# A change to a kernel

A Trainium2 kernel in raw Bass. Each change is traced through the code before it is run; then its result is given, and at the end why.

## The inputs

From the reference program:

~~~python
D_MODEL = 1024
BATCH = 1
SEQ = 1024
DEPTH = 1
D_SSM = D_MODEL
SSM_GROUP = 16
N_SSM_GROUPS = D_SSM // SSM_GROUP
SSM_STATE = 64
DT_MIN = 1e-3
DT_MAX = 1e-1
D_CONV = D_MODEL
CONV_WIDTH = 31
D_FF = ((8 * D_MODEL // 3 + 127) // 128) * 128
FFN_RESIDUAL_SCALE = 0.5
D_IN_PROJ = D_SSM + 2 * D_CONV + 2 * D_MODEL
RMS_EPS = 1e-6
LN_EPS = 1e-5
kernel_name = "macaron_s5_conformer_gated_hybrid"
~~~

The reference program's inputs, by name, type and shape:

~~~text
x: float32 [1, 1024, 1024]
norm_ffn1_g: float32 [1, 1024]
w_ffn1_up: float32 [1, 1024, 5632]
w_ffn1_down: float32 [1, 2816, 1024]
norm_mix_g: float32 [1, 1024]
w_in: float32 [1, 1024, 5120]
ssm_a_re: float32 [1, 64, 64]
ssm_a_im: float32 [1, 64, 64]
ssm_log_dt: float32 [1, 64]
ssm_b_re: float32 [1, 64, 64, 16]
ssm_b_im: float32 [1, 64, 64, 16]
ssm_c_re: float32 [1, 64, 16, 64]
ssm_c_im: float32 [1, 64, 16, 64]
ssm_d: float32 [1, 1024]
w_ssm_glu: float32 [1, 1024, 2048]
conv_dw_w: float32 [1, 31, 1, 1024]
conv_dw_b: float32 [1, 1024]
conv_ln_g: float32 [1, 1024]
conv_ln_b: float32 [1, 1024]
w_conv_pw: float32 [1, 1024, 1024]
w_out: float32 [1, 1024, 1024]
norm_ffn2_g: float32 [1, 1024]
w_ffn2_up: float32 [1, 1024, 5632]
w_ffn2_down: float32 [1, 2816, 1024]
norm_final_g: float32 [1024]
~~~

## The kernel

This version passes the check below. Parts that the changes do not touch are left out, as marked.

~~~python
from collections import namedtuple
from contextlib import ExitStack
import math
import numpy as np
import concourse.bass as bass
from concourse import mybir
from concourse.alu_op_type import AluOpType as ALU
F32 = mybir.dt.float32
F32R = mybir.dt.float32r
I32 = mybir.dt.int32
ACT = mybir.ActivationFunctionType
P = 128
D = 1024
L = 1024
KT = D // P
DFF = ((8 * D // 3 + 127) // 128) * 128
FT = DFF // P
FI = FT // 2
HW = 512
J = 8
C = L // J
SG = 16
NS = 64
NG = D // SG
GQ = P // SG
PR = GQ // 2
NP = NG // 2
# ... lines 28 to 35 left out
RSQRT_SEED = 1597463007.0
RING = 4
Proj = namedtuple("Proj", "steps z0 a0 p0 used0")
# ... lines 39 to 47 stand in the diff
C_S16, C_12, C_S167, C_22, C_ACT2, C_21, C_ACT1 = range(1, 8)
def step_at(S, p, t):
    g, i = t if isinstance(t, tuple) else (0, t)
    z = S.z0 + p * S.steps + i
    return g * 4 + z, g + z // RING, z % RING
# ... lines 53 to 69 left out
class Count:
    def __init__(self, sem):
        self.sem, self.n = sem, 0
    def up(self, ins, by=1):
# ... lines 74 to 76 left out
def build(nc, x, norm_ffn1_g, w_ffn1_up, w_ffn1_down, norm_mix_g, w_in, ssm_a_re, ssm_a_im, ssm_log_dt,
# ... lines 78 to 87 left out
    def sem(name):
        return ctx.enter_context(nc.semaphore(name))
    def sems(name, n):
        return [sem(f"{name}{i}") for i in range(n)]
    def scratch(name, shape):
        return nc.dram_tensor(name, shape, F32).ap()
    d_x = scratch("d_x", [J, P, D])
# ... lines 95 to 100 stand in the diff
    d_conv = scratch("d_conv", [KT, P, L])
    d_ga = scratch("d_ga", [KT, P, L])
    d_gb = scratch("d_gb", [KT, P, L])
    d_ma = scratch("d_ma", [KT, P, L])
    XT = sb("XT", [P, KT, L])
# ... lines 106 to 115 left out
    G = [sb(f"G{h}", [P, HW]) for h in range(2)]
    TAB = sb("TAB", [P, T_ALL])
    RT = sb("RT", [P, 2, PR, P])
    S = sb("S", [P, 2, PR, C + 1])
    TMP = sb("TMP", [P, 3, HW])
# ... lines 121 to 153 left out
    EE = tf[:, E0:E0 + 14 * NP].rearrange("p (a e r) -> p a e r", a=2, e=7)
# ... lines 155 to 160 left out
    bbq = tf[:, Q0:Q0 + 2 * PR * SG].rearrange("p (a r i) -> p a r i", a=2, i=SG)
    Q0 += 2 * PR * SG
    ctq = tf[:, Q0:Q0 + 2 * PR * SG].rearrange("p (a r i) -> p a r i", a=2, i=SG)
# ... lines 164 to 178 left out
    LS = [rt[:, 0:HW], rt[:, HW:L]]
# ... lines 180 to 215 left out
    PU = [[ctx.enter_context(nc.psum_tensor(f"PU{h}{s}", [P, HW], F32)) for s in range(2)] for h in range(2)]
    PD = [ctx.enter_context(nc.psum_tensor(f"PD{b}", [P, HW], F32)) for b in range(4)]
    PUf = [PU[0][0], PU[0][1], PU[1][0], PU[1][1]]
    R_MIX = N1
    R_GLU = R_MIX + 2 * KT
    R_PW = R_GLU + KT
    R_FFN2 = R_PW + KT // 2
# ... lines 223 to 225 left out
    gu_full, gu_free = sems("gu_full", 2), sems("gu_free", 2)
    g_ready = sems("g_ready", 2)
# ... lines 228 to 231 left out
    gain_ld, gain_tr = sem("gain_ld"), sem("gain_tr")
    rd_raw, ra_raw = sems("rd_raw", RING), sems("ra_raw", RING)
    rd_hi, rd_lo, ra_hi, ra_lo = sem("rd_hi"), sem("rd_lo"), sem("ra_hi"), sem("ra_lo")
    act_saved = sems("act_saved", 2)
    rw = sems("rw", 4)
    u_add, u_hi, u_lo, u_prod, u_c = sem("u_add"), sem("u_hi"), sem("u_lo"), sem("u_prod"), sem("u_c")
    u_s1, u_s5, u_g1, u_g2 = sem("u_s1"), sem("u_s5"), sem("u_g1"), sem("u_g2")
    t_add, t_hi, t_lo = sem("t_add"), sem("t_hi"), sem("t_lo")
    r_used, dn_full = sem("r_used"), sem("dn_full")
    xr_ld, x_add, x_st = sem("xr_ld"), sem("x_add"), sem("x_st")
    row_ld, row_bc, row_tr, par_in, vec_in = sem("row_ld"), sem("row_bc"), sem("row_tr"), sem("par_in"), sem("vec_in")
    c_ld, c_tr, c_in, b_ld = sem("c_ld"), sem("c_tr"), sem("c_in"), sem("b_ld")
# ... lines 244 to 249 stand in the diff
    def norm_at(name, key, value):
        return norm[key], NORM_BASE[name][key] + value
    FIN_STEPS = 12
    RS_STEPS = {"nf1": 11, "nmx": 12, "nf2": 12}
    GAIN = {"nf1": 0, "nmx": 1, "nf2": 2}
    m = {k: sem("m_" + k) for k in (
# ... lines 256 to 258 left out
    l = {k: sem("l_" + k) for k in (
        "ld_early ld macc vacc sum_in mean cen chain sq var sig ln_sig aff").split()}
    b_ = {k: sem("b_" + k) for k in (
# ... lines 262 to 264 left out
    cols = lambda w: w[0].rearrange("(k p) n -> p k n", p=P)
    x_rows = x[0].rearrange("(c j) d -> j c d", j=J)
    out_rows = out[0].rearrange("(c j) d -> j c d", j=J)
    hs = [slice(0, HW), slice(HW, L)]
# ... lines 269 to 274 left out
    def wait(eng, sem_, value):
        if not isinstance(value, int) or value > 0:
            eng.wait_ge(sem_, value)
    def alone(eng):
        eng.sem_inc(passed, 1)
    def proj_phase(eng, S, p, step, behind={}):
        def one(t):
            step(S, p, t)
            if t in behind:
                behind[t]()
        for t in range(RING):
            one(t)
        last = RING
        if S.steps > 2 * RING:
            last = 12 if p == 2 else 20
            with eng.Fori(1, last // RING) as g:
                for i in range(RING):
                    step(S, p, (g, i))
        for t in range(last, S.steps):
            one(t)
    @block.sync
    def _(sp):
        for j in range(4):
            sp.dma_start(XT[:, j, :], x_rows[j]).then_inc(x_ld[j], 16)
        def load_pair(src, col0, col1, raw_free):
            if raw_free is not None:
                sp.wait_ge(w_lo, raw_free)
            sp.dma_start(Wraw[:, 0], src[:, :, bass.ds(col0, P)]).then_inc(w_raw, 16)
            sp.dma_start(Wraw[:, 1], src[:, :, bass.ds(col1, P)]).then_inc(w_raw, 16)
# ... lines 304 to 310 left out
        def load_step(S, p, t):
            n, turn, slot = step_at(S, p, t)
            h, dh = divmod(p, 2)
            w = {FFN1: w_ffn1_down, OUTP: w_out, FFN2: w_ffn2_down}[S][0]
            if S is not FFN1 or p or t not in range(RING):
                sp.wait_ge(rd_lo, n - (RING - 1))
                alone(sp)
            sp.dma_start(raw_d(S, slot), rows_of(w, t, P)[:, hs[dh]]).then_inc(rd_raw[slot], 16)
            if S.a0 is not None:
                if S is not FFN1 or p or t not in range(RING):
                    sp.wait_ge(ra_lo, n - (S.z0 - S.a0 + RING - 1))
# ... lines 322 to 333 stand in the diff
        def store_rows(S, h, dst):
            for j in range(4):
                sp.wait_ge(x_add, 4 * (S.p0 + 2 * h + 1) + j + 1)
                sp.dma_start(dst[4 * h + j], xo(S, h, j)).then_inc(x_st, 16)
        def load_blocks(up, p, q, first, which):
            for i, after in which:
                s, kh = divmod(i, 2)
                col = (p + 2) * P + s * DFF if isinstance(p, int) else p * P + (2 * P + s * DFF)
                if not first:
                    sp.wait_ge(u_lo, q * 7 + (POS[after] - 7))
                    alone(sp)
                sp.dma_start(Wraw[:, s, 4 * kh:4 * kh + 4, :], up[:, 4 * kh:4 * kh + 4, bass.ds(col, P)]).then_inc(rw[i], 16)
        BLK = {"A11": (0, 6), "A12": (1, 3), "A21": (2, 7), "A22": (3, 4)}
        def store_half(r, q, h):
            sp.wait_ge(u_c, q * 7 + (C_ACT2 if h else C_ACT1))
            alone(sp)
            f = r + 2
            sp.dma_start(d_act[f][:, hs[h]] if isinstance(r, int)
                         else d_act[bass.ds(f, 1)].rearrange("a p n -> (a p) n")[:, hs[h]], G[h][:, :]).then_inc(act_saved[h], 16)
        def fast_loads(S, up, r0):
            up, q0 = cols(up), UBASE[S]
            for r in range(2):
                if r == 0:
                    sp.wait_ge(w_lo, r0 + 2)
                    load_blocks(up, 0, q0, True, list(BLK.values()))
                for p in range(2):
                    sp.wait_ge(gu_free[p], r0 + r + 1)
                    sp.dma_start(d_act[p][:, hs[r]], G[r][:, :]).then_inc(act_saved[r], 16)
            load_blocks(up, 1, q0 + 1, False, list(BLK.values()))
            with sp.Fori(0, NSP - 2) as r:
                load_blocks(up, r + 2, r + (q0 + 2), False, [BLK["A11"], BLK["A12"]])
                store_half(r, r + q0, 1)
                load_blocks(up, r + 2, r + (q0 + 2), False, [BLK["A21"]])
                store_half(r, r + q0, 0)
# ... lines 368 to 385 stand in the diff
            load_pair(wi, q * P + (1 + 2 * s) * D, q * P + (2 + 2 * s) * D, r)
        def mix_unit(q):
# ... lines 388 to 411 stand in the diff
        def y_roundtrip(q):
            sp.wait_ge(m["y_sb"], q * 2 + 2)
            dst = d_y.rearrange("(g o) (t c) -> t o g c", g=GQ, t=J)
            for t in range(J):
                sp.dma_start(dst[t], UY[t * SG:(t + 1) * SG, :].rearrange("p (g c) -> p g c", g=GQ))\
# ... lines 417 to 419 left out
            wait(sp, m["gelu_saved"], q * 16)
# ... lines 421 to 504 left out
        def glu_io(p, between=lambda: None):
# ... lines 506 to 553 left out
        for p in range(4):
            proj_phase(sp, OUTP, p, lambda S, p, t: None if p == 0 and t < RING else load_step(S, p, t),
                       {0: {6: residuals}, 2: {3: lambda: store_rows(OUTP, 0, d_x2)}}.get(p, {}))
        store_rows(OUTP, 1, d_x2)
        fast_loads(FFN2, w_ffn2_up, R_FFN2)
        sp.wait_ge(act_saved[0], 16 * (FT + RING))
        for t in range(RING):
# ... lines 561 to 572 stand in the diff
                    sp.wait_ge(b_["fin_out6"], 1)
                else:
# ... lines 575 to 582 stand in the diff
        sp.wait_ge(m["y_saved"], 16 * J * KT)
    @block.gpsimd
    def _(pool):
        g = nc.gpsimd
        g.memset(ones[:, :], 1.0 / D).then_inc(const, 1)
# ... lines 588 to 592 left out
        def step(ins):
            nonlocal n
            ins.then_inc(tab_chain, 1)
            n += 1
            pool.wait_ge(tab_chain, n)
# ... lines 598 to 610 left out
        for dst, src in small:
# ... lines 612 to 627 left out
        big = [TAB[:, i * NP * SG:(i + 1) * NP * SG].rearrange("p (r i) -> p r i", i=SG) for i in range(4)]
        step(g.tensor_tensor(big[0], Bb[:, 0], fr, ALU.mult))
        step(g.tensor_tensor(big[1], Bb[:, 1], fi, ALU.mult))
        step(g.tensor_tensor(big[2], Bb[:, 1], fr, ALU.mult))
# ... lines 632 to 639 stand in the diff
                nonlocal n
                ins.then_inc(tab_chain, 1)
                n += 1
                pool.wait_ge(tab_chain, q * PER + (base + n))
                if n in (17, 18, 19):
                    alone(pool)
            r4 = slice(q * PR, (q + 1) * PR) if isinstance(q, int) else bass.ds(q * PR, PR)
            qstep(g.tensor_copy(pwq, PW[:, :, :, r4]))
            qstep(g.tensor_copy(eeq, EE[:, :, :, r4]))
            qstep(g.tensor_copy(bbq, Bb[:, :, r4, :]))
            qstep(g.tensor_copy(ctq, CT[:, :, r4, :]))
            wait(pool, tab_saved, q * 16)
            qstep(g.tensor_copy(M8q, M8[:, r4]))
            pw_ = [[pwq[:, a, 0:nt, :].rearrange("p t r -> p r t").unsqueeze(3).to_broadcast([P, PR, nt, SG])
                    for a in range(2)] for nt in (J, J + 1)]
            def table(view, nt):
                return [view[:, a].rearrange("p r (t i) -> p r t i", i=SG) for a in range(2)]
# ... lines 657 to 663 stand in the diff
            qstep(g.tensor_tensor(ba[0], ba[0], sc, ALU.subtract))
# ... lines 665 to 683 stand in the diff
                c0, s0 = co[:, :, 0:w], si[:, :, 0:w]
                c2, s2 = co[:, :, w:2 * w], si[:, :, w:2 * w]
                qstep(g.tensor_tensor(c2, c0, c1, ALU.mult))
                qstep(g.tensor_tensor(t1, s0, s1, ALU.mult))
# ... lines 688 to 692 left out
            pool.dma_start(d_tab[bass.ds(q, 1)].rearrange("a p n -> (a p) n"), TAB[:, :]).then_inc(tab_saved, 16)
# ... lines 694 to 714 left out
    def _(pe):
        mm, tr = nc.tensor.matmul, nc.tensor.transpose
# ... lines 717 to 732 left out
        def params():
# ... lines 734 to 754 left out
        def proj_step(S, p, t, js=range(4), done=True):
# ... lines 756 to 761 left out
            for j in js:
                o_ = BANKS[p % 2][j][:, :]
                if S.a0 is None:
                    hi, lo = [b[:, t, h * HW + j * P:h * HW + (j + 1) * P] for b in (Hhi, Hlo)]
                else:
                    hi, lo = [at4(b, slot)[:, j * P:(j + 1) * P] for b in (af, alf)]
# ... lines 768 to 772 left out
                if last:
                    mm_last.then_inc(dn_full, 1)
            if done and not last:
                mm_last.then_inc(r_used, 1)
        def bank_wait(S, p, j):
            if j == 0:
                if S is FFN1 and p == 0:
                    pe.wait_ge(c_in, 8)
# ... lines 781 to 787 stand in the diff
                    pe.wait_ge(x_add, 4 * (S.p0 + p - 1))
# ... lines 789 to 795 stand in the diff
                if p == 2 and name:
                    behind = {t: lambda kq=kq: turn(name, 0, kq) for kq, t in enumerate((12, 14) if S is FFN1 else (3, 5))}
                if p == 3 and not name:
                    for t in range(RING):
# ... lines 800 to 810 left out
        def pair_half(r, s, h, ready, behind={}):
            pair_waits(r, h)
            pair_tiles(r, s, h, ready, range(KT), behind)
# ... lines 814 to 817 left out
        def pair_tiles(r, s, h, ready, ks, behind={}):
            for k in ks:
                pe.wait_ge(*ready(k, h))
# ... lines 821 to 825 left out
                if k in behind:
                    behind[k]()
            if k == KT - 1:
                last.then_inc(gu_full[h], 1)
        def ready_by(name):
# ... lines 831 to 854 stand in the diff
            pe.wait_ge(gu_free[r], r0 + h)
            for k in range(KT):
                pe.wait_ge(*ready(k, h))
# ... lines 858 to 864 left out
            last.then_inc(gu_full[r], 1)
# ... lines 866 to 892 left out
        def fast_ffn(S, r0, name, between=lambda: None):
            ready = ready_by(name)
            if name == "nf1":
                pe.wait_ge(*norm_at("nf1", "lo", 2))
            else:
                pe.wait_ge(x_add, 4 * FFN2.p0 - 2)
            plain_half(r0, 0, 0, ready)
            if name != "nf1":
                pe.wait_ge(x_add, 4 * FFN2.p0)
            plain_half(r0, 1, 0, ready, {1: lambda: turn(name, 1, 0), 4: lambda: turn(name, 1, 1)})
            between()
            for r in range(2):
                plain_half(r0, r, 1, ready)
            for x in ORD:
                product(S, 0, x)
            with pe.Fori(1, NSP) as r:
                for x in ORD:
                    product(S, r, x)
        pe.wait_ge(gain_ld, 16)
# ... lines 912 to 918 stand in the diff
            pe.wait_ge(m["mt_ld"], q * (16 * J) + 16 * J)
            pe.wait_ge(m["rot"], q + 1)
# ... lines 921 to 982 left out
        def glu(i, behind=({},) * 4):
# ... lines 984 to 1013 left out
    def _(act):
        fn = nc.scalar.activation
        act.dma_start(rows[0:KT, 0:P], norm_ffn1_g[0].rearrange("(k p) -> k p", p=P)).then_inc(gain_ld, 16)
        def x_square(j):
            act.wait_ge(x_ld[j], 16)
            if j:
                act.wait_ge(*norm_at("nf1", "sq", j))
            fn(af[:, 0:D], XT[:, j, :], ACT.Square, accum_out=tok[:, 0, j:j + 1]).then_inc(norm["sq"], 1)
        def turned(name, h, kq):
            act.wait_ge(vec_in, 1 if name == "nf1" else 3)
            for k in range(4 * kq, 4 * kq + 4):
                act.wait_ge(*norm_at(name, "tr", KT * h + k + 1))
                gain = GAIN[name] * KT + k
                fn(Hhi[:, k, hs[h]], turn_banks(name, h, kq)[k % 4][:, :], ACT.Copy, scale=vecs[:, gain:gain + 1])\
# ... lines 1028 to 1034 stand in the diff
            if h == 0:
                act.wait_ge(x_st, 16 * {"nmx": 4, "nf2": J + 4}[name])
            elif name == "nmx":
                act.wait_ge(ra_lo, 4 * FT)
            else:
                act.wait_ge(*norm_at(name, "tr", KT))
            for j in range(4):
                fn(xn(name, h, j), xo(S, h, j), ACT.Copy, scale=tok[:, 1, 4 * h + j:4 * h + j + 1]).then_inc(norm["xn"], 1)
        def squares(name, S, p):
            h, dh = divmod(p, 2)
            if S.a0 is not None:
                act.wait_ge(act_saved[0], 16 * (FT if S is FFN1 else 2 * FT))
# ... lines 1047 to 1055 left out
        def split_step(S, p, t):
            n, turn_, slot = step_at(S, p, t)
            act.wait_ge(rd_raw[slot], turn_ * 16 + 16)
            if isinstance(t, int) and t < RING:
                slot_free(S, p, t)
            else:
                g, i = t if isinstance(t, tuple) else (0, t)
                act.wait_ge(r_used, g * 4 + (S.used0 + p * (S.steps - 1) + i - RING + 1))
            fn(at4(df, slot), raw_d(S, slot), ACT.Copy).then_inc(rd_hi, 1)
            if S.a0 is not None:
                act.wait_ge(ra_raw[slot], turn_ * 16 + (16 - (S.z0 - S.a0) * 4))
                fn(at4(af, slot), raw_a(S, slot), ACT.Copy).then_inc(ra_hi, 1)
        def slot_free(S, p, t):
            if p and t == RING - 1:
# ... lines 1070 to 1077 stand in the diff
                q = UBASE[S] + NSP - 1
                act.wait_ge(u_prod, 7 * q + POS[{0: 5, 1: 6, 2: 7, 3: 4}[t]])
                if t == RING - 1:
                    act.wait_ge(u_c, 7 * q + C_ACT1)
        def params():
            act.wait_ge(row_tr, 5)
            act.wait_ge(dw_tr, KT)
            fn(par[:, :, :].rearrange("p a r -> p (a r)"), PD[0][:, 0:96], ACT.Copy).then_inc(par_in, 1)
            fn(vecs[:, KT:7 * KT], PD[0][:, 96 + KT:96 + 7 * KT], ACT.Copy).then_inc(vec_in, 1)
            fn(dvec[:, :], PD[0][0:SG, 160:160 + NG], ACT.Copy).then_inc(vec_in, 1)
            fn(wdw[:, :, :].rearrange("p k t -> p (k t)"), PD[0][:, 256:256 + KT * TAPS], ACT.Copy).then_inc(dw_in, 1)
            act.wait_ge(c_tr, 4)
            for n in range(4):
                v = PD[(n + 1) % 4][:, :].rearrange("p (r a i) -> p a r i", a=2, i=SG)
                for g2 in range(2):
                    at = slice(NS * g2, NS * g2 + NS)
# ... lines 1094 to 1125 stand in the diff
                    proj_phase(act, S, p, split_step, behind)
        def plain_silu(S, r0, saved0, r, h):
            act.wait_ge(gu_full[r], r0 + h + 1)
            wait(act, act_saved[h], r * 16 + saved0)
            fn(G[h][:, :], PU[r][0][:, :], ACT.Silu).then_inc(g_ready[h], 1)
        def hi_w(S, p, x):
            q = p + UBASE[S]
            if x in (1, 2, 4):
                act.wait_ge(rw[{1: 0, 2: 1, 4: 3}[x]], q * 16 + 16)
# ... lines 1135 to 1141 stand in the diff
        def hi_t(S, r0, n):
            base = UBASE[S] // NSP
            raw, x = T_AT[n]
            act.wait_ge(t_add, 8 * base + {1: 3, 2: 7, 3: 7, 4: 8}[n])
            if n == 1:
                act.wait_ge(gu_full[0], r0 + 2)
            elif n == 3:
                act.wait_ge(t_lo, 4 * base + 1)
            else:
                act.wait_ge(gu_full[1], r0 + 2)
            fn(BHI[x], raw, ACT.Copy).then_inc(t_hi, 1)
        def hold_s1(S, r):
            q = r + UBASE[S]
# ... lines 1155 to 1162 stand in the diff
            act.wait_ge(u_prod, q * 7 + POS[5])
            if not isinstance(q, int) or q:
                act.wait_ge(u_c, q * 7 + (C_ACT2 - 7))
            fn(s5b, PUf[2][:, :], ACT.Copy).then_inc(u_s5, 1)
        def silu_1(S, r, saved0):
            q = r + UBASE[S]
            act.wait_ge(u_prod, q * 7 + POS[2])
            act.wait_ge(act_saved[0], r * 16 + (saved0 + 32))
            fn(g1b, PUf[0][:, :], ACT.Silu).then_inc(u_g1, 1)
# ... lines 1172 to 1175 left out
        def fast_ffn(S, r0, saved0, name):
# ... lines 1177 to 1217 left out
            split_step(S, 0, 0)
            silu_1(S, r, saved0)
            split_step(S, 0, 1)
# ... lines 1221 to 1256 stand in the diff
        for kq in range(2):
            turned("nmx", 1, kq)
        act.wait_ge(tab_saved, 16 * KT)
        act.wait_ge(x_st, 16 * J)
# ... lines 1261 to 1345 left out
        def glu(i, behind=lambda s, h: None):
# ... lines 1347 to 1354 left out
        def ln_squares(c):
            for n in range(4 * c, 4 * c + 4):
                act.wait_ge(l["cen"], n + 1)
                if n % KT:
                    wait(act, l["vacc"], n - 4 - (n - 4) // KT if n >= 5 else 0)
                    act.wait_ge(b_["gl_lo"], 2 * KT)
                    dst = SQ4[n % 4]
                else:
                    act.wait_ge(l["mean"], 2)
                    dst = LS[n // KT]
# ... lines 1365 to 1416 left out
    def _(dve):
        v = nc.vector
        tt, ts, stt = v.tensor_tensor, v.tensor_scalar, v.scalar_tensor_tensor
# ... lines 1420 to 1451 left out
        def par_dt():
# ... lines 1453 to 1460 left out
        def par_mag():
            exp(mag, dtr, 2, 0)
        def par_angles():
# ... lines 1464 to 1479 left out
        def par_quadrant():
# ... lines 1481 to 1495 left out
        def par_powers():
# ... lines 1497 to 1503 left out
            for w in (1, 2, 4):
# ... lines 1505 to 1507 left out
                t1, t2 = slot(0, w), slot(1, w)
# ... lines 1509 to 1514 left out
        def par_factor():
            ar1, ai1 = one(a_re), one(a_im)
            nr, ni = slot(0, 1), PW[:, 1, 1:2]
            t1, t2, den = slot(1, 1), slot(2, 1), slot(3, 1)
# ... lines 1519 to 1525 left out
            do(tt(t1, t1, t2, ALU.add))
            do(tt(one(frfi[:, 0, :]), t1, den, ALU.mult))
            do(tt(t1, ni, ar1, ALU.mult))
            do(tt(t2, nr, ai1, ALU.mult))
# ... lines 1530 to 1536 stand in the diff
        def split_unit(u, s):
            dve.wait_ge(d_hi, u + 1)
            tt(Dlo[:, s, :], Draw[:, :], f32(Dhi[:, s, :]), ALU.subtract).then_inc(d_lo, 1)
        def split_step(S, p, t):
            n, turn_, slot = step_at(S, p, t)
            dve.wait_ge(rd_hi, n + 1)
            tt(at4(dlf, slot), raw_d(S, slot), f32(at4(df, slot)), ALU.subtract).then_inc(rd_lo, 1)
            if S.a0 is not None:
                dve.wait_ge(ra_hi, n + (S.a0 - S.z0 + 1))
                tt(at4(alf, slot), raw_a(S, slot), f32(at4(af, slot)), ALU.subtract).then_inc(ra_lo, 1)
        def rsqrt(dst, src, eps, chain, room=(NV, NT), between={}):
            i = 0
            def step(ins):
                nonlocal i
                chain.up(ins)
                if i in between:
                    between[i]()
                i += 1
                dve.wait_ge(chain.sem, chain.n)
# ... lines 1556 to 1562 left out
        def turned(name, h, kq):
            dve.wait_ge(vec_in, 1 if name == "nf1" else 3)
            for k in range(4 * kq, 4 * kq + 4):
                dve.wait_ge(*norm_at(name, "hi", KT * h + k + 1))
                gain = GAIN[name] * KT + k
                stt(Hlo[:, k, hs[h]], turn_banks(name, h, kq)[k % 4][:, :], vecs[:, gain:gain + 1], f32(Hhi[:, k, hs[h]]),
                    ALU.mult, ALU.subtract).then_inc(norm["lo"], 1)
        def rows_rsqrt(chain, cols_, halves):
            def step(ins):
                dve.wait_ge(chain.sem, chain.up(ins))
            ss, r, nv, nt, s2 = [tok[:, i, cols_] for i in range(5)]
# ... lines 1574 to 1583 left out
        def row_scale(name, h):
            dve.wait_ge(*norm_at(name, "sq", 4 * (h + 1) if name == "nf1" else 8 * (h + 1)))
            rows_rsqrt(norm_chain, slice(4 * h, 4 * h + 4), name != "nf1")
        def added(S, p, j):
            h, dh = divmod(p, 2)
            dve.wait_ge(dn_full, 4 * (S.p0 + p) + j + 1)
            at, bank = xo(S, h, j)[:, hs[dh]], BANKS[p % 2][j][:, :]
            if S is OUTP:
                ins = tt(at, bank, at, ALU.add)
            else:
                ins = stt(at, bank, 0.5, at, ALU.mult, ALU.add)
            ins.then_inc(x_add, 1)
        def rows_in(S, h):
            dve.wait_ge(xr_ld, {FFN1: 16 * (h + 1), OUTP: 64, FFN2: 96}[S])
        def added_all(S, p):
            if p % 2 == 0:
                rows_in(S, p // 2)
            for j in range(4):
                added(S, p, j)
        def proj(S, name, chained):
            for p in range(4):
# ... lines 1605 to 1610 stand in the diff
                        mid, late = (15, 18) if S is FFN1 else (5, 7)
                        behind[mid] = lambda: turned(name, 0, 0)
                        behind[late] = lambda: turned(name, 0, 1)
# ... lines 1614 to 1627 left out
        def fin_late():
            for j in (0, 1):
                added(FFN2, 3, j)
            for c in (0, 2):
                for j in (c, c + 1):
                    dve.wait_ge(b_["fin_sq"], 12 + j + 1)
                    at = XT[:, 4 + j, HW:D]
                    tt(at, at, GF[:, HW:D], ALU.mult).then_inc(b_["fin_g"], 1)
                rows_rsqrt(fin_chain, slice(4 + c, 6 + c), True)
                if c == 0:
                    for j in (2, 3):
# ... lines 1639 to 1650 stand in the diff
        def lo_w(S, p, x):
            dve.wait_ge(u_hi, (p + UBASE[S]) * 7 + POS[x])
            tt(wlo[x], raw_of[x], f32(whi[x]), ALU.subtract).then_inc(u_lo, 1)
# ... lines 1654 to 1710 left out
        def fast_ffn(S, r0, g0, saved, name):
# ... lines 1712 to 1763 left out
            def body(r):
                lo_w(S, r + 1, 1)
                for which in (S1, S3, S2):
                    add_w(S, r + 1, which)
                lo_w(S, r + 1, 5)
                lo_w(S, r + 1, 2)
                add_w(S, r + 1, S4)
                comb_s16(S, r, saved)
                lo_w(S, r + 1, 6)
                comb_12(S, r)
                lo_w(S, r + 1, 3)
                comb_s167(S, r)
                comb_22(S, r)
# ... lines 1777 to 1783 stand in the diff
            comb_s16(S, r, saved)
            comb_12(S, r)
            split_step(S, 0, 1)
            comb_s167(S, r)
            comb_22(S, r)
# ... lines 1789 to 1809 stand in the diff
        x_scale(0)
# ... lines 1811 to 1822 stand in the diff
        for kq in range(2):
            turned("nmx", 1, kq)
        dve.wait_ge(tab_saved, 16 * KT)
        dve.wait_ge(x_st, 16 * J)
        dve.wait_ge(*norm_at("nmx", "tr", 2 * KT))
# ... lines 1828 to 1865 left out
        def mix(q, first, last=False):
# ... lines 1867 to 1891 left out
            def step(ins):
                nonlocal n
                ins.then_inc(m["chain"], 1)
                n += 1
                dve.wait_ge(m["chain"], q * ROT + n)
# ... lines 1897 to 1901 left out
            t0, t1, t2 = TMP[:, 0, :], TMP[:, 1, :], TMP[:, 2, :]
# ... lines 1903 to 1944 left out
        def glu(i, behind=lambda c: None):
# ... lines 1946 to 2051 left out
~~~

## The check

Each version is built for the chip and then run in the instruction-level simulator with its race detector on. The run must end, and the outputs must be finite and agree with the reference within bounds. A version can fail by a data race, a semaphore race, a deadlock, NaN or inf, wrong values, a read of memory that it has not written, or a refusal by the build. The simulator fills memory that was never written with NaN and refuses most reads of bytes that still belong to an earlier tile.

## Change 1, to the kernel above

~~~diff
--- before.py
+++ after.py
@@ -39,9 +39,9 @@
 FFN1 = Proj(FT, 0, 0, 0, 0)
 OUTP = Proj(KT, 4 * FT, None, 4, 4 * (FT - 1))
 FFN2 = Proj(FT, 4 * FT + 4 * KT, 4 * FT, 8, 4 * (FT - 1) + 4 * (KT - 1))
-N1, N2 = FT, 2
+N1, N2 = 2, 2
 NSP = FT - 2
-UBASE = {FFN2: 0}
+UBASE = {FFN1: 0, FFN2: NSP}
 ORD = (1, 5, 2, 6, 3, 7, 4)
 POS = {x: n + 1 for n, x in enumerate(ORD)}
 S1, S3, S2, S4 = 1, 2, 3, 4
@@ -95,6 +95,7 @@
     d_x2 = scratch("d_x2", [J, P, D])
     d_act = scratch("d_act", [FT, P, L])
     d_tab = scratch("d_tab", [KT, P, T_ALL])
+    d_small = scratch("d_small", [P, 2, NP, 32])
     d_u = scratch("d_u", [P, L])
     d_y = scratch("d_y", [P, L])
     d_gelu = scratch("d_gelu", [KT, P, L])
@@ -244,6 +245,7 @@
     dw_ld, dw_tr, dw_in = sem("dw_ld"), sem("dw_tr"), sem("dw_in")
     par_chain, par_done = sem("par_chain"), sem("par_done")
     tab_chain, tab_saved = sem("tab_chain"), sem("tab_saved")
+    small_saved, small_ld = sem("small_saved"), sem("small_ld")
     norm = {k: sem("norm_" + k) for k in ("sq", "rs", "xn", "tr", "hi", "lo")}
     NORM_BASE = {"nf1": dict(sq=0, rs=0, xn=0, tr=0, hi=0, lo=0), "nmx": dict(sq=8, rs=22, xn=8, tr=16, hi=16, lo=16),
                  "nf2": dict(sq=24, rs=46, xn=16, tr=32, hi=32, lo=32)}
@@ -322,12 +324,6 @@
                     alone(sp)
                 sp.dma_start(raw_a(S, slot), rows_of(d_act, t, 1).rearrange("a p n -> (a p) n")[:, hs[h]])\
                     .then_inc(ra_raw[slot], 16)
-        def store_act(r, r0):
-            for h in range(2):
-                sp.wait_ge(gu_free[h], r + (r0 + 1))
-                sp.dma_start(d_act[r][:, hs[h]] if isinstance(r, int)
-                             else d_act[bass.ds(r, 1)].rearrange("a p n -> (a p) n")[:, hs[h]], G[h][:, :])\
-                    .then_inc(act_saved[h], 16)
         def load_rows(S, h, src):
             j0 = 0 if S is FFN1 else 4 * h
             sp.dma_start(XT[:, j0:j0 + 4, :], src[4 * h:4 * h + 4].rearrange("j c d -> c j d")).then_inc(xr_ld, 16)
@@ -368,18 +364,12 @@
                 load_blocks(up, r + 2, r + (q0 + 2), False, [BLK["A22"]])
             for h in (1, 0):
                 store_half(NSP - 2, NSP - 2 + q0, h)
-        def ffn_loads(S, up, r0):
-            up = cols(up)
-            with sp.Fori(0, FI - 1) as i:
-                for s in range(2):
-                    load_pair(up, i * (2 * P) + (s + 2) * P, i * (2 * P) + DFF + (s + 2) * P, i * 2 + (r0 + s + 2))
-                    store_act(i * 2 + s, r0)
         up1 = cols(w_ffn1_up)
         load_pair(up1, 0, DFF, None)
         for j in range(4, J):
             sp.dma_start(XT[:, j, :], x_rows[j]).then_inc(x_ld[j], 16)
         load_pair(up1, P, DFF + P, 1)
-        ffn_loads(FFN1, w_ffn1_up, 0)
+        fast_loads(FFN1, w_ffn1_up, 0)
         wi = cols(w_in)
         def mix_pair(q, s):
             r = q * 2 + (R_MIX + s)
@@ -388,24 +378,30 @@
             load_unit(Draw[:, :].rearrange("p (k n) -> p k n", n=P), wi[:, :, bass.ds(q * P, P)], q if not isinstance(q, int) or q else None)
         def glu_pair(p, r):
             load_pair(cols(w_ssm_glu), p * P, p * P + D, r)
-        mix_pair(0, 0)
-        sp.wait_ge(act_saved[0], 16 * RING)
-        sp.wait_ge(*norm_at("nf1", "tr", 2 * KT))
+        sp.wait_ge(t_lo, 4)
+        sp.wait_ge(small_saved, 16)
         for t in range(RING):
             load_step(FFN1, 0, t)
-        store_act(FT - 2, 0)
-        mix_pair(0, 1)
-        mix_unit(0)
-        store_act(FT - 1, 0)
-        load_rows(FFN1, 0, x_rows)
-        for h in range(2):
-            sp.wait_ge(act_saved[h], 16 * FT)
+        for h in (1, 0):
+            store_half(NSP - 1, NSP - 1, h)
+        def mix_first():
+            sp.wait_ge(u_lo, 7 * NSP)
+            mix_pair(0, 0)
+            sp.wait_ge(u_c, 7 * NSP)
+            mix_unit(0)
+        def first_steps(S, p, t):
+            if t == 20:
+                for h in range(2):
+                    sp.wait_ge(act_saved[h], 16 * FT * (1 if S is FFN1 else 2))
+            if t not in range(RING):
+                load_step(S, p, t)
         def next_rows():
             sp.wait_ge(*norm_at("nmx", "tr", KT))
             load_rows(FFN1, 1, x_rows)
         for p in range(4):
-            proj_phase(sp, FFN1, p, lambda S, p, t: None if p == 0 and t in range(RING) else load_step(S, p, t),
-                       {3: lambda: store_rows(FFN1, 0, d_x), 20: next_rows} if p == 2 else {})
+            proj_phase(sp, FFN1, p, load_step if p else first_steps,
+                       [{3: mix_first, 20: lambda: load_rows(FFN1, 0, x_rows)}, {3: lambda: mix_pair(0, 1)},
+                        {3: lambda: store_rows(FFN1, 0, d_x), 20: next_rows}, {}][p])
         store_rows(FFN1, 1, d_x)
         sp.wait_ge(tab_saved, 16 * KT)
         sp.dma_start(TAB[:, 0:T_CAR], d_tab[0, :, 0:T_CAR]).then_inc(m["ba_ld"], 16)
@@ -561,12 +557,9 @@
             load_step(FFN2, 0, t)
         for h in (1, 0):
             store_half(NSP - 1, NSP - 1 + UBASE[FFN2], h)
-        sp.wait_ge(x_st, 16 * 2 * J)
-        load_rows(FFN2, 1, d_x2)
-        load_rows(FFN2, 0, d_x2)
-        def acts_stored():
-            for h in range(2):
-                sp.wait_ge(act_saved[h], 16 * 2 * FT)
+        def rows_after_mix(h):
+            sp.wait_ge(x_st, 16 * 2 * J)
+            load_rows(FFN2, h, d_x2)
         def store_out(h):
             for j in range(4 * h, 4 * h + 4):
                 if j == 6:
@@ -575,8 +568,8 @@
                     sp.wait_ge(b_["fin_out"], min(j, 6) + 1)
                 sp.dma_start(out_rows[j], XT[:, j, :]).then_inc(out_saved, 16)
         for p in range(4):
-            proj_phase(sp, FFN2, p, lambda S, p, t: None if p == 0 and t in range(RING) else load_step(S, p, t),
-                       {0: {3: acts_stored}, 2: {20: lambda: store_out(0)}}.get(p, {}))
+            proj_phase(sp, FFN2, p, load_step if p else first_steps,
+                       [{20: lambda: rows_after_mix(0)}, {20: lambda: rows_after_mix(1)}, {20: lambda: store_out(0)}, {}][p])
         store_out(1)
         sp.wait_ge(out_saved, 16 * J)
         sp.wait_ge(m["u_saved"], 16 * KT)
@@ -632,8 +625,28 @@
         step(g.tensor_tensor(big[3], Bb[:, 0], fi, ALU.mult))
         step(g.tensor_tensor(Bb[:, 0], big[0], big[1], ALU.subtract))
         step(g.tensor_tensor(Bb[:, 1], big[2], big[3], ALU.add))
+        pool.wait_ge(t_lo, 4)
+        XTf = XT[:, 4:7, :].rearrange("p j d -> p (j d)")
+        cs32 = XTf[:, 0:2 * NP * 32].rearrange("p (a r c) -> p a r c", a=2, c=32)
+        c32, s32 = cs32[:, 0], cs32[:, 1]
+        step(g.memset(c32[:, :, 0:1], 1.0))
+        step(g.memset(s32[:, :, 0:1], 0.0))
+        for e in range(5):
+            w = 2 ** e
+            c1, s1 = [EE[:, a, e, :].unsqueeze(2).to_broadcast([P, NP, w]) for a in range(2)]
+            t1 = XTf[:, 2 * D:2 * D + NP * w].rearrange("p (r c) -> p r c", c=w)
+            c0, s0 = c32[:, :, 0:w], s32[:, :, 0:w]
+            c2, s2 = c32[:, :, w:2 * w], s32[:, :, w:2 * w]
+            step(g.tensor_tensor(c2, c0, c1, ALU.mult))
+            step(g.tensor_tensor(t1, s0, s1, ALU.mult))
+            step(g.tensor_tensor(c2, c2, t1, ALU.subtract))
+            step(g.tensor_tensor(s2, s0, c1, ALU.mult))
+            step(g.tensor_tensor(t1, c0, s1, ALU.mult))
+            step(g.tensor_tensor(s2, s2, t1, ALU.add))
+        pool.dma_start(d_small, cs32).then_inc(small_saved, 16)
+        pool.wait_ge(small_saved, 16)
         base = n
-        PER = 4 + 1 + 6 + 7 + 2 + 6 * 7
+        PER = 4 + 1 + 6 + 1 + 6 + 2 * 6
         def tile_table(q):
             n = 0
             def qstep(ins):
@@ -657,7 +670,7 @@
             def wide(src, nt):
                 return [src[:, a].unsqueeze(2).to_broadcast([P, PR, nt, SG]) for a in range(2)]
             ba, ca = table(BA, J), table(CA, J + 1)
-            bw, cw = wide(bbq, J), wide(ctq, J + 1)
+            bw, cw, ncw = wide(bbq, J), wide(ctq, J + 1), wide(bbq, J + 1)
             sc = TAB[:, T_COS:T_COS + PR * J * SG].rearrange("p (r t i) -> p r t i", r=PR, i=SG)
             qstep(g.tensor_tensor(ba[0], pw_[0][0], bw[0], ALU.mult))
             qstep(g.tensor_tensor(sc, pw_[0][1], bw[1], ALU.mult))
@@ -665,19 +678,21 @@
             qstep(g.tensor_tensor(ba[1], pw_[0][0], bw[1], ALU.mult))
             qstep(g.tensor_tensor(sc, pw_[0][1], bw[0], ALU.mult))
             qstep(g.tensor_tensor(ba[1], ba[1], sc, ALU.add))
+            qstep(g.tensor_scalar(bbq, ctq, -1.0, None, ALU.mult))
             sc9 = TAB[:, T_COS:T_COS + PR * (J + 1) * SG].rearrange("p (r t i) -> p r t i", r=PR, i=SG)
             qstep(g.tensor_tensor(ca[0], pw_[1][0], cw[0], ALU.mult))
             qstep(g.tensor_tensor(sc9, pw_[1][1], cw[1], ALU.mult))
             qstep(g.tensor_tensor(ca[0], ca[0], sc9, ALU.subtract))
-            qstep(g.tensor_tensor(ca[1], pw_[1][0], cw[1], ALU.mult))
-            qstep(g.tensor_tensor(sc9, pw_[1][1], cw[0], ALU.mult))
+            qstep(g.tensor_tensor(ca[1], pw_[1][0], ncw[1], ALU.mult))
+            qstep(g.tensor_tensor(sc9, pw_[1][1], ncw[0], ALU.mult))
             qstep(g.tensor_tensor(ca[1], ca[1], sc9, ALU.add))
-            qstep(g.tensor_scalar(ca[1], ca[1], -1.0, None, ALU.mult))
             co = COS.rearrange("p (r c) -> p r c", c=C)
             si = SIN.rearrange("p (r c) -> p r c", c=C)
-            qstep(g.memset(co[:, :, 0:1], 1.0))
-            qstep(g.memset(si[:, :, 0:1], 0.0))
-            for e in range(7):
+            for a, dst in enumerate((co, si)):
+                pool.dma_start(dst[:, :, 0:32], d_small[:, a, r4, :]).then_inc(small_ld, 16)
+            pool.wait_ge(small_ld, q * 32 + 32)
+            alone(pool)
+            for e in (5, 6):
                 w = 2 ** e
                 c1, s1 = [eeq[:, a, e, :].unsqueeze(2).to_broadcast([P, PR, w]) for a in range(2)]
                 t1 = Bsc[:, 0:PR * w].rearrange("p (r c) -> p r c", c=w)
@@ -781,7 +796,7 @@
                 if p == 1 and S in UBASE:
                     pe.wait_ge(u_c, 7 * (UBASE[S] + NSP))
                 elif p == 1:
-                    pe.wait_ge(gu_free[0], {FFN1: FT, OUTP: R_FFN2}[S])
+                    pe.wait_ge(gu_free[0], R_FFN2)
                 if p == 3 and S is not FFN2:
                     pe.wait_ge(*norm_at("nmx" if S is FFN1 else "nf2", "lo", KT))
                 if p >= 2:
@@ -789,7 +804,7 @@
                 if p == 2 and S is OUTP:
                     pe.wait_ge(b_["m_lo"], 2 * KT)
             if j == 2 and p == 1 and S not in UBASE:
-                pe.wait_ge(gu_free[1], {FFN1: FT, OUTP: R_FFN2}[S])
+                pe.wait_ge(gu_free[1], R_FFN2)
         def proj(S, name):
             for p in range(4):
                 behind = {}
@@ -831,24 +846,10 @@
             return lambda k, h: norm_at(name, "lo", KT * h + k + 1)
         def first_pair(r, name):
             ready = ready_by(name)
-            if name == "nf1":
-                pe.wait_ge(*norm_at("nf1", "lo", 2))
-            else:
-                pe.wait_ge(x_add, {"nmx": 4 * OUTP.p0, "nf2": 4 * FFN2.p0}[name] - 2)
+            pe.wait_ge(x_add, 4 * OUTP.p0 - 2)
             pair_half(r, 0, 0, ready, {4: lambda: turn(name, 1, 0), 7: lambda: turn(name, 1, 1)})
-            if name != "nf1":
-                pe.wait_ge(x_add, {"nmx": 4 * OUTP.p0, "nf2": 4 * FFN2.p0}[name])
+            pe.wait_ge(x_add, 4 * OUTP.p0)
             pair_half(r, 0, 1, ready)
-        def ffn(r0, name, between=lambda: None):
-            ready = ready_by(name)
-            first_pair(r0, name)
-            between()
-            for h in range(2):
-                pair_half(r0 + 1, 1, h, ready)
-            with pe.Fori(1, FI) as i:
-                for s in range(2):
-                    for h in range(2):
-                        pair_half(i * 2 + (r0 + s), s, h, ready)
         def plain_half(r0, r, h, ready, behind={}):
             if h == 0:
                 pe.wait_ge(w_lo, r0 + r + 1)
@@ -912,7 +913,7 @@
         tr(PD[3][:, 0:KT], rows[0:KT, 0:P], ident[0:KT, 0:KT]).then_inc(gain_tr, 1)
         for kq in range(2):
             turn("nf1", 0, kq)
-        ffn(0, "nf1", params)
+        fast_ffn(FFN1, 0, "nf1", params)
         proj(FFN1, "nmx")
         mix_ready = ready_by("nmx")
         def s5_outputs(q):
@@ -1028,7 +1029,7 @@
                     .then_inc(norm["hi"], 1)
         def x_scale(h):
             act.wait_ge(*norm_at("nf1", "rs", RS_STEPS["nf1"] * (h + 1)))
-            for j in (4 * h, 4 * h + 1):
+            for j in (4 * h,):
                 fn(XT[:, j, :], XT[:, j, :], ACT.Copy, scale=tok[:, 1, j:j + 1]).then_inc(norm["xn"], 1)
         def scaled(name, S, h):
             act.wait_ge(*norm_at(name, "rs", RS_STEPS[name] * (h + 1)))
@@ -1070,8 +1071,6 @@
                 act.wait_ge(dn_full, 4 * (S.p0 + p))
             elif p:
                 act.wait_ge(r_used, S.used0 + p * (S.steps - 1) + t - 2)
-            elif S is FFN1:
-                act.wait_ge(*norm_at("nf1", "sq", J))
             elif S is OUTP:
                 act.wait_ge(m["u_full1"], KT)
             else:
@@ -1094,32 +1093,29 @@
                     fn(CT[at, n // 2, (n % 2) * 16:(n % 2) * 16 + 16, :], v[at, g2], ACT.Copy).then_inc(c_in, 1)
         def split_pair(r, s, wait_used=True):
             act.wait_ge(w_raw, r * 32 + 32)
-            if wait_used:
+            if isinstance(r, int) and r in (R_MIX, R_MIX + 1):
+                act.wait_ge(u_prod, 7 * NSP)
+            elif wait_used:
                 act.wait_ge(gu_full[1], r - 1)
             fn(Whi[s][:, :, :, :], Wraw[:, :, :, :], ACT.Copy).then_inc(w_hi, 1)
         def split_unit(u, s, used, value):
             act.wait_ge(d_raw, u * 16 + 16)
             wait(act, used, value)
             fn(Dhi[:, s, :], Draw[:, :], ACT.Copy).then_inc(d_hi, 1)
-        def pair(r0, saved0, r, s, split=True):
-            for h in range(2):
-                act.wait_ge(gu_full[h], r + (r0 + 1))
-                wait(act, act_saved[h], r * 16 + saved0)
-                fn(G[h][:, :], PU[h][0][:, :], ACT.Silu).then_inc(g_ready[h], 1)
-            if split:
-                split_pair(r + (r0 + 2), s)
         def proj(S, name):
             for p in range(4):
                 behind = {}
                 if p:
                     behind[3] = lambda: squares(name, S, p - 1)
+                if p < 2 and S is FFN1:
+                    behind[20] = lambda: split_pair(R_MIX + p, p)
                 if p == 2 and name:
                     early, mid, late = (12, 15, 18) if S is FFN1 else (4, 5, 7)
                     behind[early] = lambda: scaled(name, S, 0)
                     behind[mid] = lambda: turned(name, 0, 0)
                     behind[late] = lambda: turned(name, 0, 1)
                 if p == 0 and S is not OUTP:
-                    proj_phase(act, S, p, lambda S, p, t: None if t in range(RING) else split_step(S, p, t))
+                    proj_phase(act, S, p, lambda S, p, t: None if t in range(RING) else split_step(S, p, t), behind)
                 elif p == 0:
                     proj_phase(act, S, p, lambda S, p, t: None if t in range(RING) else split_step(S, p, t), {RING - 1: lambda: m_hi(1)})
                 else:
@@ -1135,7 +1131,7 @@
             else:
                 act.wait_ge(u_add, q * 4 + {5: S1, 7: S3, 6: S2, 3: S4}[x])
             if isinstance(p, int) and p == 0:
-                act.wait_ge(dn_full, 4 * S.p0)
+                act.wait_ge(*(norm_at("nf1", "sq", J) if S is FFN1 else (dn_full, 4 * S.p0)))
             else:
                 act.wait_ge(u_prod, q * 7 + (POS[x] - 7))
             fn(whi[x], raw_of[x], ACT.Copy).then_inc(u_hi, 1)
@@ -1155,8 +1151,6 @@
             act.wait_ge(u_prod, q * 7 + POS[1])
             if not isinstance(q, int) or q:
                 act.wait_ge(u_c, q * 7 + (C_S167 - 7))
-            else:
-                act.wait_ge(dn_full, 4 * S.p0)
             fn(s1b, PUf[0][:, :], ACT.Copy).then_inc(u_s1, 1)
         def hold_s5(S, r):
             q = r + UBASE[S]
@@ -1221,36 +1215,22 @@
             silu_2(S, r)
             split_step(S, 0, 2)
             split_step(S, 0, 3)
-        def ffn(S, r0, saved0):
-            pair(r0, saved0, 0, 0)
-            if S is FFN1:
-                params()
-            pair(r0, saved0, 1, 1)
-            with act.Fori(1, FI - 1) as i:
-                for s in range(2):
-                    pair(r0, saved0, i * 2 + s, s)
-            pair(r0, saved0, FT - 2, 0, S is FFN1)
-            for t in range(RING):
-                split_step(S, 0, t)
-            pair(r0, saved0, FT - 1, 1, S is FFN1)
         for j in range(4):
             x_square(j)
+        split_pair(0, 0, False)
         x_scale(0)
         act.wait_ge(gain_tr, 1)
         fn(vecs[:, 0:KT], PD[3][:, 0:KT], ACT.Copy).then_inc(vec_in, 1)
-        split_pair(0, 0, False)
         turned("nf1", 0, 0)
         turned("nf1", 0, 1)
         for j in range(4, J):
             x_square(j)
+        split_pair(1, 1, False)
         x_scale(1)
-        split_pair(1, 1, False)
-        for kq in range(2):
-            turned("nf1", 1, kq)
         act.wait_ge(row_ld, 16 * 10)
         fn(prow[:, 2, :].rearrange("r (a p) -> r a p", a=2), ldt[:, :].unsqueeze(2).to_broadcast([NP, 2, NS]),
            ACT.Copy).then_inc(row_bc, 1)
-        ffn(FFN1, 0, 0)
+        fast_ffn(FFN1, 0, 0, "nf1")
         proj(FFN1, "nmx")
         squares("nmx", FFN1, 3)
         scaled("nmx", FFN1, 1)
@@ -1530,7 +1510,7 @@
             do(tt(t1, t1, t2, ALU.subtract))
             tt(one(frfi[:, 1, :]), t1, den, ALU.mult).then_inc(par_done, 1)
             dve.wait_ge(par_done, 1)
-        par_steps = {2: (par_dt, par_mag), 3: (par_angles, par_quadrant), 4: (par_powers, par_factor)}
+        par_steps = (par_dt, par_mag, par_angles, par_quadrant, par_powers, par_factor)
         def split_pair(r, s):
             dve.wait_ge(w_hi, r + 1)
             tt(Wlo[s][:, :, :, :], Wraw[:, :, :, :], f32(Whi[s][:, :, :, :]), ALU.subtract).then_inc(w_lo, 1)
@@ -1605,6 +1585,8 @@
                 behind = {}
                 if p:
                     behind[2] = lambda: added_all(S, p - 1)
+                if p < 2 and S is FFN1:
+                    behind[20] = lambda: split_pair(R_MIX + p, p)
                 if p == 2:
                     behind[3] = chained
                     if name:
@@ -1639,12 +1621,6 @@
                         added(FFN2, 3, j)
             dve.wait_ge(b_["fin_g"], 8)
             ts(XT[:, 6, :], XT[:, 6, :], tok[:, 1, 6:7], None, ALU.mult).then_inc(b_["fin_out6"], 1)
-        def pair(r0, g0, r, s, split=True):
-            for h in range(2):
-                dve.wait_ge(g_ready[h], r + (g0 + 1))
-                tt(G[h][:, :], G[h][:, :], PU[h][1][:, :], ALU.mult).then_inc(gu_free[h], 1)
-            if split:
-                split_pair(r + (r0 + 2), s)
         def plain_act(r0, g0, r, h):
             dve.wait_ge(g_ready[h], g0 + r + 1)
             tt(G[h][:, :], G[h][:, :], PU[r][1][:, :], ALU.mult).then_inc(gu_free[r], 1)
@@ -1777,7 +1753,13 @@
                 lo_w(S, r + 1, 7)
                 comb_21(S, r)
                 lo_w(S, r + 1, 4)
-            with dve.Fori(1, NSP - 1) as r:
+            static = 1
+            if S is FFN1:
+                for par_step in par_steps:
+                    body(static)
+                    par_step()
+                    static += 1
+            with dve.Fori(static, NSP - 1) as r:
                 body(r)
             r = NSP - 1
             split_step(S, 0, 0)
@@ -1789,21 +1771,8 @@
             split_step(S, 0, 2)
             comb_21(S, r)
             split_step(S, 0, 3)
-        def ffn(S, r0, g0):
-            pars = par_steps if S is FFN1 else {}
-            for r in range(6):
-                pair(r0, g0, r, r % 2)
-                for par_step in pars.get(r, ()):
-                    par_step()
-            with dve.Fori(3, FI - 1) as i:
-                for s in range(2):
-                    pair(r0, g0, i * 2 + s, s)
-            pair(r0, g0, FT - 2, 0, S is FFN1)
-            for t in range(RING):
-                split_step(S, 0, t)
-            pair(r0, g0, FT - 1, 1, S is FFN1)
         def x_scale(h):
-            for j in (4 * h + 2, 4 * h + 3):
+            for j in (4 * h + 1, 4 * h + 2, 4 * h + 3):
                 ts(XT[:, j, :], XT[:, j, :], tok[:, 1, j:j + 1], None, ALU.mult).then_inc(norm["xn"], 1)
         dve.wait_ge(const, 3)
         row_scale("nf1", 0)
@@ -1811,12 +1780,10 @@
         split_pair(0, 0)
         for kq in range(2):
             turned("nf1", 0, kq)
+        split_pair(1, 1)
         row_scale("nf1", 1)
         x_scale(1)
-        split_pair(1, 1)
-        for kq in range(2):
-            turned("nf1", 1, kq)
-        ffn(FFN1, 0, 0)
+        fast_ffn(FFN1, 0, 0, 0, "nf1")
         proj(FFN1, "nmx", lambda: row_scale("nmx", 0))
         added_all(FFN1, 3)
         row_scale("nmx", 1)
~~~

### Trace

1. Hunks in order.
- N1 22 → 2; UBASE gains FFN1: 0 and FFN2 becomes NSP.
- New DRAM `d_small`; new semaphores `small_saved`, `small_ld`.
- SP: `store_act` and `ffn_loads` go. FFN1 uses `fast_loads`, new waits before its four preloads, `mix_first`, `first_steps`, and row loads placed inside phases.
- SP, FFN2: both `load_rows` move from before the phases to step 20 of p=0 and p=1; the `act_saved` wait moves to t=20.
- Pool: a 32-column cos/sin table is built in XT[4:7], saved and reloaded; `ca[1]` uses a negated copy in `bbq`; PER changes.
- PE: bank waits, `first_pair`, `fast_ffn` for FFN1.
- ACT: `x_scale` takes one row; changed waits in `slot_free`, `split_pair`, `hi_w`, `hold_s1`; splits move to step 20.
- DVE: parameter steps between six static bodies; three rows in `x_scale`; splits at step 20.

2. Constants. FT = (2730+127)//128 = 22, NSP = 20, NP = 32, PR = 4. Pairs 0 and 1 give `w_lo` = 2, and R_MIX = 2 makes the mix pair wait `w_raw` for 2*32+32 = 96, the third pair load. For FFN2, q starts at 20. FFN1 makes 20 block loads: p=0, p=1 and 18 loop trips. So `rw` at q*16+16 agrees.

3. Pool count. `qstep` runs 4 copies, M8q, 6 for ba, 1 negation, 6 for ca, and 2*6 for e=5,6: 30. PER = 4+1+6+1+6+12 = 30. `bbq` is overwritten after ba's last step is waited on. ca[1] becomes pw0*(-ct1) + pw1*(-ct0), the old negated sum. This closes.

4. Small table. cs32 uses 2*32*32 = 2048 floats, and t1 starts at 2048 with at most 32*16 = 512, inside 3072. `c32[:, :, 0:1]` is memset, and each e doubles w up to 32, so every column saved has been written. The save is waited on before any reload. Each trip's two reloads raise `small_ld` by 32 and the wait is q*32+32, a full total. Can the raw preloads collide with XT[4:7]? SP waits `small_saved` 16 before them, which closes that. The placement of `tf` and of the fast path's buffers is in omitted lines.

5. FFN1 activation rows. Does SP read d_act[0..3] before the stores land? SP no longer waits `act_saved[0]` there. Earlier in `fast_loads` it issued `store_half(18, 18, 0)`, after `u_c` >= 18*7+7. That result follows `silu_1` at r=18, which waits `act_saved[0]` >= 18*16+32 = 320. At that moment only 20 half-0 stores have been issued (rows 0 to 19), so all 20 have fully landed. Phase p=0 reads half 0, and its loop trips cover t=4..19. Rows 20 and 21 come after `first_steps` waits for 16*22 on both halves. The suspicion closes on those two waits.

6. Mix loads in FFN1. After t=3 of p=0, SP waits `u_lo` 140 and `u_c` 140, then loads pair 2. ACT splits it at 20 after `u_prod` 140. DVE follows through `w_hi`. In p=1 the next load waits `w_lo` 3, supplied by DVE at step 20 of p=0. SP's loads in the p=0 loop need only steps that the engines can take, so no cycle forms.

7. FFN1 residual rows. SP loads half 0 behind t=20 of p=0. DVE first needs it in `added_all(FFN1, 0)`, behind step 2 of p=1, with threshold 16*(0+1) = 16. One load suffices and it has already been issued. Half 1 is loaded behind 20 of p=2, and needed behind 2 of p=3 only as `added_all(S, 2)`, threshold 32. This closes.

8. `hold_s1` drops its `dn_full` wait. FFN2 at r=0 has q=20 and still waits `u_prod` >= 20*7+1. PE issues that product after the OUTP matmuls, and the Trainium skill's tensor engine page says matmuls complete in program order. The previous readers are covered by `u_c` >= 20*7+C_S167-7. It closes. `x_scale` still gives four `xn` increments per half, one from ACT and three from DVE.

9. FFN2 residual rows. The new list is `[{20: lambda: rows_after_mix(0)}, {20: lambda: rows_after_mix(1)}, {20: lambda: store_out(0)}, {}][p]`. Each call adds 16 to `xr_ld`. The consumer is unchanged: `dve.wait_ge(xr_ld, {FFN1: 16 * (h + 1), OUTP: 64, FFN2: 96}[S])`, the same threshold for both halves. What is the count before FFN2? The OUTP wait needs at least 64. In the passing version, two FFN2 loads of 16 had to reach 96, so the count was at least 64; a larger one would let the 96 wait pass with a load outstanding. The printed FFN1 loads give 32 of it. So 64 is the consistent figure: half 0 brings 80, and 96 needs half 1.

10. When does DVE wait? In `proj`, `behind[2] = lambda: added_all(S, p - 1)` for p=1 calls `added_all(FFN2, 0)`, and 0 % 2 == 0 calls `rows_in(FFN2, 0)`. So DVE has done split steps 0, 1, 2 of p=1 and stops at `xr_ld` >= 96.

11. Can SP reach its p=1 step 20 meanwhile? `proj_phase` issues t=0..3, then a loop for t=4..19, then t=20 with its callback. Each `load_step` waits `rd_lo` >= n-3. With z = z0+22 as the index of p=1's first step, DVE has left `rd_lo` at z+3. Load t=6 needs z+3 and passes. Load t=7 needs z+4, which only DVE's split step 3 of p=1 supplies. SP stops at t=7, thirteen steps before the half-1 load.

12. Is there another supplier? `rd_lo` is incremented in DVE's `split_step` only, and DVE's queue is in order behind the `xr_ld` wait. The remaining `load_rows` call sits in SP's own stream, behind the blocked load. DVE waits on SP's second row load, and SP waits on DVE's fourth split. FFN1 escaped because its threshold grows with h.

13. The remaining FFN2 wait, `first_steps` at t=20 of p=0, asks 16*44 on both `act_saved`; all 44 stores per half are issued by then, so it closes.

14. Ranking. The cycle in steps 9 to 12 holds on every schedule. It is met late, in the second phase of FFN2's down projection. The earlier traced accesses are ordered; what remains is buffer overlap in omitted lines. The forecast is a deadlock between SP and DVE.

Verdict before the run: it deadlocks (chance of passing: 4 in 100).

### Result

The version deadlocked.

~~~text
DeadlockException: Deadlock detected!
simulate(): machine quiescent with 7 timeline(s) still parked — deadlock:
  Core 0: DVE waits for SP, SP waits for DVE.
  The program has branches, so an instruction said to be still to come may never run.
  Core 0: DVE is stuck at I-12859 (EventSemaphore, just before kernel.py:1574): xr_ld (Sem156) is 80 and must be >= 96. SP I-1670 (DMACopy, kernel.py:329) would add 16, but comes 13 instructions after I-1640, where SP is stuck.
  Core 0: SP is stuck at I-1640 (EventSemaphore, just before kernel.py:320): rd_lo (Sem133) is 145 and must be >= 146. DVE I-12868 (TensorTensor, kernel.py:1523) would add 1, but comes 5 instructions after I-12859, where DVE is stuck; 34 more instructions would add to it.
  Core 0: PL is stuck at I-13215 (EventSemaphore, just after kernel.py:728): barrier_Pool_Activation_PE_DVE_SP_gather (Sem96) is 0 and must be >= 4. SP I-13212 (Drain, just after kernel.py:569) would add 1, but comes 180 instructions after I-1640, where SP is stuck; 3 more instructions would add to it.
  Core 0: ACT is stuck at I-9804 (Activation, kernel.py:1055): x_add (Sem157) is 32 and must be >= 33. DVE I-12860 (TensorScalarPtr, kernel.py:1574) would add 1, but comes 1 instruction after I-12859, where DVE is stuck; 15 more instructions would add to it.
  Core 0: PE is stuck at I-7499 (EventSemaphore, just before kernel.py:785): rd_lo (Sem133) is 145 and must be >= 146. DVE I-12868 (TensorTensor, kernel.py:1523) would add 1, but comes 5 instructions after I-12859, where DVE is stuck; 34 more instructions would add to it.
~~~

## Trying a fix

Steps 9 to 12 found this fault: DVE's `xr_ld` is 80 against 96, SP's `rd_lo` is 145 against 146. The wait, not the moved loads, is at fault: `rows_in` must ask 80 for half 0 and 96 for half 1.

~~~diff
--- before.py
+++ after.py
@@ -1575,5 +1575,5 @@
             ins.then_inc(x_add, 1)
         def rows_in(S, h):
-            dve.wait_ge(xr_ld, {FFN1: 16 * (h + 1), OUTP: 64, FFN2: 96}[S])
+            dve.wait_ge(xr_ld, {FFN1: 16 * (h + 1), OUTP: 64, FFN2: 80 + 16 * h}[S])
         def added_all(S, p):
             if p % 2 == 0:
~~~

The stuck wait passes at 80, which only half 0's load completes. Half 1's load follows SP's `rd_lo` wait at t=20 of p=1, hence DVE splits after this wait, so its increments cannot be mistaken for half 0's. Half 1 is awaited at 96 in p=3, after its issue in p=1. The remaining risk is a hidden fault: the last phases have not run, and buffer overlaps sit in omitted lines. Chance of passing: 84 in 100.

The patched version passed the check.

The run confirms that the cycle is gone and that no second fault hid behind it in the simulator; the patched version was not run on a chip. The patch cures the fault: it lowers only half 0's threshold, adds no order, and keeps the later row loads. Each hunk of the change ran only with the others, so none is proven alone. `if n in (17, 18, 19):` was left as it stood.

## Why change 1 failed

A wait may demand only loads that their issuer can reach without work that the waiting engine does after that wait. That comes from the code: each queue runs in order. Before the change both row loads stood ahead of the phases, so 96 needed no split that DVE makes after its wait; the four preloads in front of them wait only for splits up to the end of OUTP. At 80 the new wait is also safe: half 1's increments are ordered after it. A chip would hang too; the Trainium skill's page on hangs names unsatisfiable semaphore waits.

The trace in hindsight. Steps 9 to 12 decided it, and they hold; the result bears out step 9's inferred base of 64. Step 6 is false in one order: `mix_first` loads pair 2 after its `u_lo` wait for 140, and its `u_c` wait for 140 stands after that load, before `mix_unit(0)`. The patched version keeps that order and passes.

Step 4 admits that the placement of `tf` and the fast buffers is left out. Step 8's "The previous readers are covered by" `u_c` rests on the unseen placement of `s1b`; `u_c` says nothing of users during OUTP. The patched version keeps both places and passes the simulator.

Step 3 counted `PER` but did not look at the markers `if n in (17, 18, 19):`, although the change moved the steps that they number. No message ties a fault to them, and the patched version passes with them unchanged.

To carry over. When a load is moved from before a phased loop into a later step of it, recheck every consumer's threshold: a wait must not demand a load that its issuer reaches only through work that the consumer does after that wait, such as the freeing of a ring slot.
